# A change to a kernel

A Trainium2 kernel in Tile. Each change is traced through the code before it is run; then its result is given, and at the end why.

## The inputs

From the reference program:

~~~python
D_MODEL = 1024
BATCH = 1
SEQ = 512
DEPTH = 2
GRID_W = 64
CTX_LEN = 256
HEAD_DIM = 64
ROPE_BASE = 10000.0
EPS = 1e-6
NEG_INF = -1e30
Q_BLOCK = 128
MLA_HEADS = 8
MLA_NOPE = 64
MLA_ROPE = 32
MLA_V = 64
MLA_Q_RANK = 256
MLA_KV_RANK = 128
MLA_IN = MLA_Q_RANK + MLA_KV_RANK + MLA_ROPE
NA_HEADS = 8
NA_KR_MAX = 8
NA_KC = 16
NA_CB = 16
NA_KB = 2 * NA_KC
SWA_HEADS = 16
SWA_KV_HEADS = 2
SWA_WINDOW = 128
SWA_BLOCK = 128
D_FF = (-(-8 * D_MODEL // 3) + 255) // 256 * 256
EVEN_IN = MLA_IN + 3 * NA_HEADS * HEAD_DIM
EVEN_OUT = MLA_HEADS * MLA_V + NA_HEADS * HEAD_DIM
ODD_IN = (SWA_HEADS + 2 * SWA_KV_HEADS) * HEAD_DIM
ODD_OUT = SWA_HEADS * HEAD_DIM
N_EVEN = (DEPTH + 1) // 2
N_ODD = DEPTH // 2
kernel_name = 'hybrid_mla_natten_swa_dit'
_drawn_inputs = setup_inputs
def setup_inputs(seed: int = 0) -> dict:
    key = jax.random.key(seed)
    ks = jax.random.split(key, 20)
    nrm = jax.random.normal
    f32 = jnp.float32
    return {
        'x': nrm(ks[0], (BATCH, SEQ, D_MODEL), f32),
        'c': nrm(ks[1], (BATCH, D_MODEL), f32),
        'ctx': nrm(ks[2], (BATCH, CTX_LEN, D_MODEL), f32),
        'c_ctx': nrm(ks[3], (D_MODEL,), f32),
        'mod_w': nrm(ks[4], (DEPTH, D_MODEL, 6 * D_MODEL), f32) * (0.5 * D_MODEL ** -0.5),
        'mod_b': nrm(ks[5], (DEPTH, 6 * D_MODEL), f32) * 0.02,
        'even_w_in': nrm(ks[6], (N_EVEN, D_MODEL, EVEN_IN), f32) * D_MODEL ** -0.5,
        'mla_q_norm': 1.0 + 0.02 * nrm(ks[7], (N_EVEN, MLA_Q_RANK), f32),
        'mla_kv_norm': 1.0 + 0.02 * nrm(ks[8], (N_EVEN, MLA_KV_RANK), f32),
        'mla_w_q_up': nrm(ks[9], (N_EVEN, MLA_Q_RANK, MLA_HEADS * (MLA_NOPE + MLA_ROPE)), f32) * MLA_Q_RANK ** -0.5,
        'mla_w_uk': nrm(ks[10], (N_EVEN, MLA_HEADS, MLA_KV_RANK, MLA_NOPE), f32) * MLA_NOPE ** -0.5,
        'mla_w_uv': nrm(ks[11], (N_EVEN, MLA_HEADS, MLA_KV_RANK, MLA_V), f32) * MLA_KV_RANK ** -0.5,
        'na_rel_bias': 0.2 * nrm(ks[12], (N_EVEN, NA_HEADS, 2 * NA_KR_MAX - 1, 2 * NA_KC - 1), f32),
        'even_w_out': nrm(ks[13], (N_EVEN, EVEN_OUT, D_MODEL), f32) * EVEN_OUT ** -0.5,
        'odd_w_in': nrm(ks[14], (N_ODD, D_MODEL, ODD_IN), f32) * D_MODEL ** -0.5,
        'swa_sinks': nrm(ks[15], (N_ODD, SWA_HEADS), f32),
        'odd_w_out': nrm(ks[16], (N_ODD, ODD_OUT, D_MODEL), f32) * ODD_OUT ** -0.5,
        'ffn_w_gate_up': nrm(ks[17], (DEPTH, D_MODEL, 2 * D_FF), f32) * D_MODEL ** -0.5,
        'ffn_w_down': nrm(ks[18], (DEPTH, D_FF, D_MODEL), f32) * D_FF ** -0.5,
        'final_norm': 1.0 + 0.02 * nrm(ks[19], (D_MODEL,), f32),
    }
def setup_inputs(seed=0):
    import zlib
    import numpy as np
    out = dict(_drawn_inputs(seed))
    spreads = {}
    factors = {'mla_q_norm': 8.0,
     'mla_kv_norm': 8.0,
     'na_rel_bias': 8.0,
     'swa_sinks': 28.791,
     'final_norm': 8.108}
    for name, (base, spread) in spreads.items():
        noise = np.random.default_rng([zlib.crc32(name.encode()), seed]).standard_normal(out[name].shape)
        drawn = base * np.exp(spread * noise) if base else spread * noise
        out[name] = jnp.asarray(drawn.astype(out[name].dtype))
    for name, factor in factors.items():
        out[name] = (out[name] * factor).astype(out[name].dtype)
    return out
~~~

## The kernel

This version passes the check below. Parts that the changes do not touch are left out, as marked.

~~~python
from collections import deque
from contextlib import ExitStack, contextmanager
import numpy as np
import concourse.bass as bass
from concourse import mybir
from concourse._compat import with_exitstack
F32 = mybir.dt.float32
F32R = mybir.dt.float32r
AF = mybir.ActivationFunctionType
ALU = mybir.AluOpType
P = 128
D = 1024
KT = D // P
NL = 512
NX = 256
NT = NL + NX
GW = 64
NBLK = 4
EPS = 1e-6
BIG = -1e30
NFF = 22
DIRECT = (2, 3)
FIRST_STEPS = (5, 10), (6, 12)
CHUNKS = ((0, 4), (4, 4), (8, 4), (12, 4), (16, 4), (20, 2)), ((0, 3), (3, 3), (6, 4), (10, 4), (14, 4), (18, 4))
MLA_SCALE = 96.0 ** -0.5
LOWEST = -3.0e38
LATS = slice(0, NL)
CTXS = slice(NL, NT)
HT = NT // 2
TOK1, TOK2 = slice(0, HT), slice(HT, NT)
BUFS = dict(b=24, part=4, st=12, wr=3, wh=3, wl=3, p=8, ph=4, pl=4, sm=10, nb=2)
SIZES = dict(b=3072, st=3072, p=3072, nb=3072, wr=4096, wh=4096, wl=4096, ph=2048, pl=2048, sm=96)
PBUFS = dict(s=3, t=2, o=1, d=2)
LAG = 1
EV = "dr"
QF = 0
LQ, EACH = 50, 0
NR = "nb"
PE_MODS = ((0, 1), (0, 0), (0, 4), (0, 5))
# ... lines 40 to 46 stand in the diff
VP = 0
TURN1, MANY = (0,), 0
RK, RQ, RL, SQ = (2, 0), (0, 0), (0, 0), 1
PT = (("p", "p", "p", "wr"), ("p", "p", "p", "wr"), ("p",))
COPY = ("vva", "vvva", "vva")
L3 = 50
SCHED = dict(schedule_with_timeline_sim=True)
TURN = ("ttd", "ttd", "td")
LOWER = 150
LOE = {(0, 2, 0): None, (0, 2, 1): None, (0, 5, 0): None, (0, 5, 1): 1, (1, 2, 0): None, (1, 2, 1): None, (1, 5, 0): None, (1, 5, 1): None}
# ... lines 57 to 63 stand in the diff
HB = 8
NEAR = (((0, 0, 256), (256, NL, NX)), ((256, 128, 192), (448, 64, 64), (0, NL, NX)),
        ((256, 256, 192), (448, 192, 64), (0, NL, NX)), ((0, 256, 512),))
NEAR_TILES = ((0, 1, 4, 5), (4, 5, 1, 6), (4, 5, 2, 7), (2, 3, 4, 5))
def pieces(c):
    cut = [(slice(max(c.start, x.start), min(c.stop, x.stop)), v) for v, x in enumerate((LATS, CTXS))]
    return [(x, v) for x, v in cut if x.start < x.stop]
def span(n):
    return max(0, n - 1), min(NBLK, n + 2)
@with_exitstack
def hybrid_kernel(ctx: ExitStack, tc, I, out):
    nc = tc.nc
    sb = ctx.enter_context(tc.tile_pool(name="sb"))
    ps = ctx.enter_context(tc.tile_pool(name="ps", bufs=1, space=bass.MemoryType.PSUM))
    dr = ctx.enter_context(tc.tile_pool(name="dr", bufs=1, space=bass.MemoryType.DRAM))
    count = [0]
    def T(tag, shape, dt=F32):
        count[0] += 1
        if tag not in SIZES:
            return sb.tile(shape, dt, tag=tag, name=f"{tag}_{count[0]}", bufs=BUFS.get(tag, 1))
        n = int(np.prod(shape[1:]))
        t = sb.tile([P, SIZES[tag] // (2 if dt == mybir.dt.bfloat16 else 4)], dt, tag=tag, name=f"{tag}_{count[0]}",
                    bufs=BUFS[tag])[: shape[0], :n]
        if len(shape) == 3:
            t = t.rearrange("p (a b) -> p a b", a=shape[1])
        return t
    def B(dt=F32, tag="b"):
        return T(tag, [P, NT], dt)
    def PS(tag):
        count[0] += 1
        return ps.tile([P, 512], F32, tag=tag, name=f"ps{tag}_{count[0]}", bufs=PBUFS[tag])
    ring = [0]
    def PG():
        ring[0] += 1
        return PS("stsdtsd"[ring[0] % 7])
    V, S, G, PE = nc.vector, nc.scalar, nc.gpsimd, nc.tensor
    def dma(o, i, eng=None):
        return (eng or nc.sync).dma_start(f(o), f(i))
    def f(ap):
        return ap.bitcast(F32) if ap.dtype == F32R else ap
    silu, marks = [], {}
    def behind(ins, *before):
        for x in before:
            tc.add_manual_dep(ins.ins, x.ins.name, mybir.DependencyInfo(mybir.DependencyClass.NoSync,
                              mybir.DependencyReason.DATA), reason="products in one run")
        return ins
    def in_turn(*ins):
        for a, b in zip(ins, ins[1:]):
            behind(b, a)
    def const(name, shape, dt=F32, eng=None):
        t = T(name if dt is F32 else "nb", shape, F32)
        dma(t, I[name], eng)
        if dt is F32:
            return t
        r = T(name + "_r", shape, dt)
        marks["cast"] = behind(S.copy(r, t), *silu)
        return r
    cond_col, pick = T("cond_col", [P, KT, 32]), T("pick", [P, 2])
    dma(cond_col, I["cond_col"])
    cond = T("cond", [P, 2, D])
    X = [B() for _ in range(KT)]
    for k in range(KT):
        load = dma(X[k][:, LATS], I["xc"][k, :, LATS], (nc.sync, S)[k % 2])
    silu.append(behind(S.activation(cond_col, cond_col, AF.Silu), load))
    ident_r = const("ident", [P, P], F32R, G)
    ident_cast = marks["cast"]
    dma(pick, I["pick"], G)
    modb = const("modb", [P, 96], eng=G)
    def load_cond(v, load, use):
        behind(dma(cond[:, v, :], I["cond"][v].partition_broadcast(P)), load)
        behind(S.activation(cond[:, v, :], cond[:, v, :], AF.Silu), use)
    ident = f(ident_r)
    eps = T("eps", [P, 1])
    V.memset(eps, EPS)
    ones = T("ones", [P, P])
    V.memset(ones, 1.0)
    zeros = T("zeros", [P, 1])
# ... lines 141 to 154 stand in the diff
                        w = two[:, k // 2 - 2] if k > 3 else T("nb", [P, 512])
                    else:
                        w = T("st", [P, 512]) if comp == 1 else T(("ph", "pl")[k // 2 % 2], [P, 512])
# ... lines 158 to 164 stand in the diff
            for v in range(2):
                r = MOD[l, comp, v][:, 2 * c : 2 * c + 2]
                at = l * 48 + comp * 8 + 2 * c
                V.scalar_tensor_tensor(r, d[:, :4].rearrange("p (m x) -> p m x", x=2)[:, :, v], one,
                                       modb[:, at : at + 2], op0=ALU.add, op1=ALU.add)
                for m in range(2):
                    MOD[l, comp, v, 2 * c + m] = r[:, m : m + 1]
            yield
    def mod_tile(l, comp, m, vecs):
        at, ts, one = l * 48 + comp * 8 + m, {}, float(comp in (1, 4))
        if late:
            w = late[0]()
            G.dma_start(w, I["mod_w"][at])
            for v in vecs:
                if (l, comp, v) not in MOD:
                    MOD[l, comp, v] = T(f"mod{l}{comp}{v}", [P, 8])
                    first[l, comp, v] = m
                V.tensor_tensor_reduce(out=T("p", [P, D], mybir.dt.bfloat16), in0=w, in1=cond[:, v, :], op0=ALU.mult, op1=ALU.add,
                                       scale=1.0, scalar=0.0, accum_out=MOD[l, comp, v][:, m : m + 1])
                if m == KT - 1:
                    a = first.get((l, comp, v), 0)
                    t = MOD[l, comp, v][:, a:]
                    V.scalar_tensor_tensor(t, t, one, modb[:, at + a - m : at + 1], op0=ALU.add, op1=ALU.add)
                    for k in range(a, KT):
                        MOD[l, comp, v, k] = MOD[l, comp, v][:, k : k + 1]
            yield
            return
        for v in vecs:
            if m == 0:
                MOD[l, comp, v] = T(f"mod{l}{comp}{v}", [P, 8])
            ts[v] = MOD[l, comp, v][:, m : m + 1]
            first[l, comp, v] = m + 1
        if dense[0]:
            rs, ws = [], []
            for i in range(2):
                w, c = T(("ph", "pl")[i], [P, 512]), slice(512 * i, 512 * i + 512)
                dma(w, I["mod_w"][at, :, c])
                if 0 in vecs:
                    junk = T("p", [P, 512], mybir.dt.bfloat16)
                    behind(V.tensor_tensor_reduce(out=junk, in0=w, in1=cond[:, 0, c], op0=ALU.mult, op1=ALU.add, scale=1.0,
                                                  scalar=ts[0] if i else 0.0, accum_out=ts[0]), *started)
                ws.append(w)
            if 0 in vecs:
                V.scalar_tensor_tensor(ts[0], ts[0], one, modb[:, at : at + 1], op0=ALU.add, op1=ALU.add)
                MOD[l, comp, 0, m] = ts[0]
                yield
            if 1 in vecs:
                tile[0] += 1
                by_dve = TURN1[tile[0] % len(TURN1)] if tile[0] < MANY else 0
                for i, w in enumerate(ws):
                    c = slice(512 * i, 512 * i + 512)
                    if by_dve:
                        V.tensor_tensor_reduce(out=T("p", [P, 512], mybir.dt.bfloat16), in0=w, in1=cond[:, 1, c], op0=ALU.mult,
                                               op1=ALU.add, scale=1.0, scalar=ts[1] if i else 0.0, accum_out=ts[1])
                        continue
                    rs.append(T("part", [P, 1]))
                    G.tensor_tensor(w, w, cond[:, 1, c], op=ALU.mult)
                    S.activation(w, w, AF.Identity, accum_out=rs[i])
                if rs:
                    V.tensor_tensor(ts[1], rs[0], rs[1], op=ALU.add)
                V.scalar_tensor_tensor(ts[1], ts[1], one, modb[:, at : at + 1], op0=ALU.add, op1=ALU.add)
                MOD[l, comp, 1, m] = ts[1]
                yield
            return
        w = T("wr", [P, D])
        dma(w, I["mod_w"][at])
        for v, t in ts.items():
            junk = T("pl", [P, D], mybir.dt.bfloat16)
            V.tensor_tensor_reduce(out=junk, in0=w, in1=cond[:, v, :], op0=ALU.mult, op1=ALU.add, scale=1.0, scalar=0.0,
                                   accum_out=t)
            V.scalar_tensor_tensor(t, t, one, modb[:, at : at + 1], op0=ALU.add, op1=ALU.add)
            MOD[l, comp, v, m] = t
            yield
    def component(l, comp):
        if (l, comp) in PE_MODS:
            yield from mods_pe(l, comp, PG if dense[0] else PQ)
            return
# ... lines 242 to 248 stand in the diff
        for comp in (2, 4, 3, 5):
            for m in range(KT):
                yield from mod_tile(1, comp, m, (0,))
    mods = all_mods()
    def bg(n=1):
        for _ in range(n):
            next(mods, None)
    def mod(*which):
        while which not in MOD:
            bg()
        return MOD[which]
    def load_w(src, kt, m, eng=None, tag=None, after=()):
        r = T("wr", [P, kt * m])
        dma(r, src)
        h, lo = (B(F32R, tag)[:, : kt * m] if tag else T(x, [P, kt * m], F32R) for x in ("wh", "wl"))
        behind(S.copy(h, r), *after[:1])
        behind((G if eng else V).tensor_tensor(lo, r, f(h), op=ALU.subtract), *after[1:])
        return tuple(x.rearrange("p (k m) -> p k m", k=kt) for x in (h, lo))
    def mm3(outs, w, mov, first=True, last=True):
        wh, wl = w
        n = len(mov)
        begin = None
        for o, c in outs:
            for k, (mh, ml) in enumerate(mov):
                ins = PE.matmul(o, wh[:, k], mh[:, c], start=first and k == 0, stop=False)
                begin = begin or ins
                PE.matmul(o, wh[:, k], ml[:, c], start=False, stop=False)
                PE.matmul(o, wl[:, k], mh[:, c], start=False, stop=last and k == n - 1)
        return begin
    def banks(cols, get, rows=P):
        return [(get()[:rows, : c.stop - c.start], c) for c in cols]
    def PQ():
        return PS("d")
    outs = [0, None]
    def PO():
        if PBUFS["o"] > 1:
            return PS("o")[:, :NX]
        outs[0] += 1
        return outs[1][:, HALVES[outs[0] % 2]]
    def split(src, eng=None, dst=None):
        p, n = src.shape
        h, lo = dst or (B(F32R), B(F32R))
        marks["cast"] = S.copy(h[:p, :n], src)
        marks["split"] = (eng or V).tensor_tensor(lo[:p, :n], src, f(h[:p, :n]), op=ALU.subtract)
        return h, lo
    def spread(o, col):
        return PE.transpose(o, col, ident)
    def square_sum(acc, src, c, tag="p", eng=None):
        n = c.stop - c.start
        t = B(tag=tag)
        marks["square"] = S.activation(t[:, :n], src[:, c], AF.Square)
        if acc is None:
            return t
        marks["add"] = (eng or V).tensor_tensor(acc[:, :n], acc[:, :n], t[:, :n], op=ALU.add)
        return acc
    def rstd(acc, nfeat, c, r, get=PQ, tag="p"):
        n, accs = c.stop - c.start, [x for x in acc if x is not None] if type(acc) is list else [acc]
        m, d = n // P, get()
        col = T("sm", [P, 6, 2]).rearrange("p a b -> p (a b)")[:, :m]
        for j, a in enumerate(accs):
            for i in range(m):
                x = PE.matmul(d[:, i : i + 1], a[:, i * P : (i + 1) * P], ones[:, :1], start=i + j == 0,
                              stop=j == len(accs) - 1, skip_group_check=True)
                marks["sum"] = behind(x, *([marks["sum"]] if i + j else []))
        marks["root"] = S.activation(col, d[:, :m], AF.Sqrt, bias=eps, scale=1.0 / nfeat)
        marks["diag"] = V.reciprocal(col, col)
        for i in range(0, n, 512):
            w = min(512, n - i)
            d = get() if r is not None else PS("o")
            for j in range(0, w, P):
                at = (i + j) // P
                marks["spread"] = spread(d[:, j : j + P], col[:, at : at + 1].to_broadcast([P, P]))
            if r is None:
                return d
            S.copy(r[:, c.start + i : c.start + i + w], d[:, :w])
    class Columns:
        def __init__(self, bank, start):
            self.bank, self.start = bank, start
        def __getitem__(self, at):
            return self.bank[:, at[1].start - self.start : at[1].stop - self.start]
    def rms(srcs, c, r, get=PQ, tag="p"):
# ... lines 330 to 332 left out
        rstd(acc, P * len(srcs), c, r, get, tag)
    def modulate(dst, src, k, r, l, comp, v, c, eng=None, after=()):
# ... lines 335 to 340 left out
    class Norm:
        def __init__(self, src, use, eng=None, order=range(KT), two=None):
            self.src, self.use, self.eng, self.acc, self.order, self.two, self.marks = src, use, eng, None, order, two, {}
        def add(self, k, c):
            if c is self.two:
                self.acc = self.acc if k else [None] * 4
                i = (k > 3) + (k > 5) + (k > 6)
                self.acc[i] = square_sum(self.acc[i], self.src[k], c, eng=(G, V)[min(i, 1)])
# ... lines 349 to 358 left out
    def modulated(src, l, comp, eng=None, two=None):
# ... lines 360 to 365 left out
    def rope(dst, src, tabs, swap, scale=1.0, tag="b", eng=None):
# ... lines 367 to 370 left out
        eng = eng or G
# ... lines 372 to 374 left out
    def finish_pair(po, dn, nq):
        rc = T("sm", [P, 6, 2])
        V.reciprocal(rc[:, :nq], dn[:, :nq])
        for q0, n in ((0, 4), (4, 2))[: 1 if nq == 4 else 2]:
            c, d, wide = slice(q0 * P, (q0 + n) * P), PS("t"), T("pl", [P, 512])
            S.copy(wide[:, : n * P].rearrange("p (q s x) -> p q s x", s=2, x=64),
                   rc[:, q0 : q0 + n].unsqueeze(3).to_broadcast([P, n, 2, 64]))
            for i in range(n):
                spread(d[:, i * P : (i + 1) * P], wide[:, i * P : (i + 1) * P])
# ... lines 384 to 400 left out
    def units_of(lanes):
        size = lambda unit: sum(len(qs) for _, _, qs in unit)
        full, rest = [[] for _ in lanes], []
        for i, (_, blocks, qs) in enumerate(lanes):
# ... lines 405 to 413 left out
            elif rest and size(rest[-1] + cur) <= 4:
# ... lines 415 to 450 left out
    def latent_lane(h, qs, blocks):
        sc = PS("s")
        for i, n in enumerate(qs):
            h.scores(sc[:, i * NX : (i + 1) * NX], n, CTXS)
        for i, n in enumerate(qs):
# ... lines 456 to 461 left out
            take(p, slice(w, w + NX), sc[:, i * NX : (i + 1) * NX], zeros.to_broadcast([P, NX]), h.start, h.mx(n))
            take(p, slice(0, w), s, h.bias(n), h.mx(n), h.mx(n))
            exps(p, slice(0, w + NX), h.mx(n), h.dn(n))
# ... lines 465 to 479 left out
    def context_lane(h, qs, blocks):
        sc, p = PS("s"), B(tag="p")
        for i, n in enumerate(qs):
            c = slice(i * NX, (i + 1) * NX)
            h.scores(sc[:, c], n, CTXS)
            take(p, c, sc[:, c], zeros.to_broadcast([P, NX]), -LOWEST, h.mx(n))
            exps(p, c, h.mx(n), h.dn(n))
            for j in range(2):
                blocks[n, 4 + j] = p[:, i * NX + j * P : i * NX + (j + 1) * P]
        yield True
    def job(lanes, use, then=None):
        all_blocks = [{} for _ in lanes]
        for (h, qs), blocks in zip(lanes, all_blocks):
            yield from (context_lane if qs[0] > 3 else latent_lane if h.reach else near_lane)(h, qs, blocks)
        yield False
        o = PO()
        yield from weighted(o, [(h.v, blocks, qs) for (h, qs), blocks in zip(lanes, all_blocks)])
        use(o)
        if then:
            beside(then)
    def pair_jobs(hs, po, ctx_q, then):
        for qs in (((4, 5),) if ctx_q else ()) + ((0, 1), (2, 3)):
            c = slice(qs[0] * P, qs[0] * P + NX)
# ... lines 503 to 527 left out
        while side_work and (gen is None or gen in side_work):
            step()
    rate, len_jobs = [(0, 0)], [1]
    def attend(jobs, lag=LAG):
        todo = deque()
        outs[1] = PS("o") if PBUFS["o"] == 1 else None
        for j in jobs:
# ... lines 535 to 540 left out
            for x in pattern:
# ... lines 542 to 544 left out
                elif x == "f":
                    front = front and next(j)
                elif back:
# ... lines 548 to 561 left out
    def put_q(ts, scale, hi=None, lo=None, after=()):
        def use(src, c):
            for side, t in enumerate(ts):
                r, x = slice(64 * side, 64 * side + 64), slice(64 - 64 * side, 128 - 64 * side)
                if scale is None:
                    behind((hi or S.copy)(t[r, c], src[r]), *after)
                    (lo or G).tensor_tensor(t[x, c], src[r], f(t[r, c]), op=ALU.subtract)
# ... lines 569 to 601 left out
    def project(src, use, cols=(LATS, CTXS), m=P, every=2, eng=None, w=None, get=PQ):
        w = w or load_w(src, KT, m, eng)
        for c in cols:
            o, _ = banks([c], get, m)[0]
# ... lines 606 to 612 left out
    def keys_of(v, side, mixed=None):
        def get(kt):
            t, i = (v, kt) if kt < 6 else (mixed, kt - 6)
            return t[:, i * P + 64 * side : i * P + 64 * side + 64]
        return get
# ... lines 618 to 643 left out
    def chunk(comp, c):
        o, ins = PM(), []
        for k in range(KT):
            if k % 2 == 0:
                w = T("st", [P, 512]) if comp == 1 else T(("ph", "pl")[k // 2 % 2], [P, 512])
                fetch(w, I["mod_wp"][PE_MODS.index((0, comp)), c, k // 2])
            g = slice(32 * (k % 4), 32 * (k % 4) + 32)
            ins.append(PE.matmul(o[g, :NX], cond_col[:, k], w[:, NX * (k % 2) : NX * (k % 2) + NX], start=k < 4, stop=k > 3))
        run(ins[0], ins[-1])
        return o
    def chunk_put(comp, c, o):
        t, d = T("p", [P, NX]), PM()
        marks["sums"] = S.copy(t, o[:, :NX])
# ... lines 657 to 665 left out
    def load_start(k):
        w = T("wr", [P, 512])
        load = fetch(w, I["w_start"][k])
        if k < 6:
            t = T(("wh", "wl")[k % 2], [P, 1024], F32R)
# ... lines 671 to 688 left out
    for comp in (0, 1):
# ... lines 690 to 705 left out
    for c in range(4):
# ... lines 707 to 732 left out
        if c == 1:
            for k in range(KT):
                fetch(X[k][:, CTXS], I["xc"][k, :, CTXS])
# ... lines 736 to 753 left out
    def beside(gen):
        side_work.append(gen)
        return gen
    def nb_tiles(h):
        ts = [T("nb", [P, NT]) for i in range(2)]
        for i in range(2):
            dma(ts[i], I["nb"][h, i])
# ... lines 761 to 769 left out
    def gain(tiles, g0, col):
        for c in (LATS, CTXS):
            d, n = PQ(), c.stop - c.start
# ... lines 773 to 778 left out
    def gained(groups):
        d, m = PQ(), NT // P
        n = m * len(groups)
        col = T("sm", [P, 6, 2]).rearrange("p a b -> p (a b)")[:, :n]
        for i, (tiles, _) in enumerate(groups):
            acc = None
            for t in tiles:
                s = B()
                if SQ:
                    G.tensor_tensor(s, t, t, op=ALU.mult)
# ... lines 789 to 795 left out
        for i, (tiles, _) in enumerate(groups):
# ... lines 797 to 800 left out
        for i, (tiles, g0) in enumerate(groups):
# ... lines 802 to 804 left out
    rope0 = T("rope0", [P, 2, NL])
    behind(dma(rope0, I["rope0"]), marks["start"])
# ... lines 807 to 809 left out
    def projections():
        for p in range(2):
            yield from project(I["w_in0"][p], put_q(sets[p][0], 0.125), get=PG)
            yield from project(I["w_in0"][p + 4], put_k(sets[p][1], KC[0]), get=PG)
        for x in AFTER:
            if x in "012":
                lat_raw[int(x)] = B()
                yield from project(I["w_in0"][8 + int(x)], put(lat_raw[int(x)]), get=PG)
            elif x == "k":
                kr.append(B())
                yield from project(I["w_kr"], put_rope(kr[0], rope0, SWAP8, 32, tag="p"), m=32, get=PG)
            else:
                raws.append(B(tag="p"))
                i = int(x) - 5
                yield from project(I["w_in0"][(2, 6, 3, 7)[i]], put(raws[i], scale=(0.125, 1.0)[i % 2]), get=PG)
    def split_pair(p):
        tag = ("b", "st")[p - 2]
        q, k = raws[2 * p - 4 : 2 * p - 2]
        how = S.copy, G.tensor_copy, V.tensor_copy
        sets.append((new_q(tag), new_k(tag)))
        put_q(sets[p][0], None, how[RQ[p - 2]], (G, V)[RL[p - 2]])(q, slice(0, NT))
        yield
        put_k(sets[p][1], KC[1], how[RK[p - 2]])(k, slice(0, NT))
        yield
# ... lines 834 to 838 left out
    def up(w, mov, use):
        for c in (LATS, CTXS):
            o = banks([c], PQ)
            mm3(o, w, mov)
            use(*o[0])
            yield
    VM, KR, QR, KA, QA, ready = [], [], [], [], ([], []), []
    kn, qn, wu = [], [], {}
    ROPE, NOPE, USED = (slice(64, 96), slice(32, 64)), (slice(0, 64), slice(64, 128)), (slice(0, 96), slice(0, 128))
    def latent_norms():
        groups = [(lat_raw[2:], 2), (lat_raw[:2], 0)]
        yield from gained(groups)
        wu["ckv"], wu["cq"] = groups
    def mla_prepare():
        wu["kv"] = load_w(I["w_ukv"], 2, 512, G)
        w = load_w(I["w_qr"], 2, 256, G)
        wu["qn"] = load_w(I["w_qn"], 2, 512, G)
        KR.extend(split(kr[0][:32, :NT], V))
        yield
        yield from pair_ups(0)
        for i in range(2):
            t = B()
            yield from up(cut(w, i * P, P), wu["cq"], put_rope(t, rope0, SWAP8, scale=MLA_SCALE, eng=V if "r" in EV and i == 0 else None))
            QR.append(split(t, V))
            if i == 0:
                ready.append(latent_operands(0))
    def pair_ups(p):
        kn.append(B())
        qn.append(B())
        wk = wu["kv"]
        yield from up(cut((wk[0][:, 0:1], wk[1][:, 0:1]), p * P, P), wu["ckv"], put(kn[p]))
        yield from up(cut(wu["qn"], p * P, P), wu["cq"], put(qn[p], scale=MLA_SCALE))
        if p % 2 == VP:
            yield from values(p - VP)
    def values(p):
        VM.extend(B() for _ in range(2))
        wk = wu["kv"]
        for t in range(0, 6, 2):
            o = PQ()
            for i in range(2):
                tok = slice((t + i) * P, (t + i + 1) * P)
                three(o[:, i * NX : (i + 1) * NX], [x[:, tok] for x in wu["ckv"][0]],
                      [x[:, 1, p * P : p * P + NX] for x in wk], True, True)
            for j in range(2):
                copy(VM[p + j][:, t * P : (t + 2) * P].rearrange("p (t c) -> p t c", c=P),
                     o.rearrange("p (t j c) -> p t j c", t=2, j=2)[:, :, j])
            yield
    def latent_operands(h):
        p, s = divmod(h, 2)
        r, u = NOPE[s], USED[s]
        rr = slice(32 * (h % 4), 32 * (h % 4) + 32)
        if p < 2:
            if p == 0:
                KA.append([T("st", [P, NT], F32R) for _ in range(2)])
            QA[s].append([T("st", [P, NT], F32R) for _ in range(2)])
            for t in [*(KA[s] if p == 0 else ()), *QA[s][p]] if s else ():
                (V if "z" in EV else G).memset(f(t[:32]), 0.0)
            if p == 0:
                for i in range(2):
                    V.tensor_copy(KA[s][i][ROPE[s]], KR[i][:32])
        (ka, kc), (qa, qb) = KA[s], QA[s][p % 2]
        for x, (hi, lo) in ((kn[p], (ka, kc)), (qn[p], (qa, qb))):
            S.copy(hi[r], x[r])
            (V if "l" in EV and p < 1 else G).tensor_tensor(lo[r], x[r], f(hi[r]), op=ALU.subtract)
        for t, x in zip((qa, qb), QR[h // 4]):
            if "d" in EV:
                dma(t[ROPE[s]], x[rr])
            else:
                G.dma_start(t[ROPE[s]], x[rr])
        def scores(o, q, keys):
            q = slice(q * P, (q + 1) * P)
            PE.matmul(o, qa[u, q], ka[u, keys], start=True, stop=False)
            PE.matmul(o, qb[u, q], ka[u, keys], start=False, stop=False)
            PE.matmul(o, qa[u, q], kc[u, keys], start=False, stop=True)
        return scores
    VX = []
    def mix():
        t = B()
        for i in range(2):
            VX.append(t[:, 2 * P * i : 2 * P * i + 2 * P])
# ... lines 919 to 930 stand in the diff
            po = B()
            sums, mins = T("sm", [P, 6, 2]), T("sm", [P, 6, 2])
            hs = []
            for s in range(2):
                t1, ks = sets[p]
                hs.append(Head(s, stacked_scores(t1[s], ks[s]), keys_of(VN[p], s, VX[p]), None, nb_tiles(2 * p + s), -LOWEST, sums, mins))
            yield from pair_jobs(hs, po, True, finish(po, sums, 6))
            while len(sets) < min(p + 2, 4):
                step()
            ON.append(po)
    i = 0
    for _ in projections():
        i += 1
        bg(int(i * DBG) - int(i * DBG - DBG))
    dense[0] = False
    attend(na_jobs())
    drain()
    def in_rows(src, dst=None):
        h, lo = dst or (B(F32R), B(F32R))
        half_blocks = lambda x: x[:, LATS].rearrange("p (n r c) -> p r n c", n=GW // HB, c=HB)
        rows = lambda x: x[:, LATS].rearrange("p (r n c) -> p r n c", n=GW // HB, c=HB)
        S.copy(rows(h), half_blocks(src))
        S.copy(h[:, CTXS], src[:, CTXS])
        V.tensor_tensor(rows(lo), half_blocks(src), rows(f(h)), op=ALU.subtract)
        V.tensor_tensor(lo[:, CTXS], src[:, CTXS], f(h[:, CTXS]), op=ALU.subtract)
        return h, lo
    OM, O = [], []
    def mla_jobs():
        phase[0], lower[0] = 1, LOWER
        rate[0] = STEPS[1], BG[0][4]
        ready.append(latent_operands(1))
        for h in range(8):
            p, s = divmod(h, 2)
            if s == 0:
                g = beside(pair_ups(p + 1)) if p < 3 else None
                po = B()
                sums, mins = T("sm", [P, 6, 2]), T("sm", [P, 6, 2])
            yield from head_jobs(Head(s, ready[h], keys_of(VM[p], s), lambda n: (0, 4), lambda n: zeros.to_broadcast([P, NL]),
                                      -LOWEST, sums, mins), po, finish(po, sums, 6) if s else None)
            if s == 0 and g:
                drain(g)
            if h < 6:
                ready.append(latent_operands(h + 2))
            if h == 6:
                O.extend(in_rows(o) for o in ON)
            if s == 1:
                OM.append(po)
    attend(mla_jobs())
    drain()
    dense[0] = True
    late.append(lambda: T("rope0", [P, D]))
    H = []
    for k in range(KT):
        t = B()
        dma(t, I["xn"][k])
        H.append(t)
    O += [in_rows(o, (B(F32R, "st"), B(F32R, "st"))) for o in OM]
    def add_residual(m, o, l, comp, v, c, dst=None, base=None):
        base = base or H[m]
        if c is TOK2:
            for x, v in pieces(c):
                ins = add_residual(m, o[:, x.start - HT : x.stop - HT], l, comp, v, x, dst, base)
            return ins
        g = mod(l, comp, v, m)
        return V.scalar_tensor_tensor((dst or base)[:, c], o, g, base[:, c], op0=ALU.mult, op1=ALU.add)
    def fetched(m, c, tag="p"):
        t = B(tag=tag)
        G.dma_start(t[:, c], home[m][:, c])
        return t
    ahead, soon = {}, []
    def kept_w(src, m):
        if 2 < m < 6:
            soon.append(load_w(I["w_in1"][(8, 9, 0)[m - 3]], KT, P))
        return ahead[m]
    def keep_groups(k0, kc):
        n = NT // (kc * P)
        for a in range(0, KT, n):
            z = min(a + n, KT)
            r, t = T("wr", [P, n * kc * P]), [T("nb", [P, NT], F32R) if a == 0 else B(F32R, "st") for _ in range(2)]
            c = slice(0, (z - a) * kc * P)
            dma(r[:, c].rearrange("p (m c) -> p m c", m=z - a),
                I["w_dn"][0, a:z, :, k0 * P : (k0 + kc) * P].rearrange("m p c -> p m c"))
# ... lines 1013 to 1015 left out
    def output(src, mov, l, comp, streams, norm, units, dst=None, keep=False, base=None, wait=0):
        rest, kept, done = iter(()), [], []
        for i, (c, v) in enumerate(streams):
# ... lines 1019 to 1022 left out
            for m in range(KT):
# ... lines 1024 to 1028 left out
                if i and norm.two:
                    behind(ins, *(own[x] for x in {2: ("sum",), 4: ("spread",)}.get(m, ())))
                    before = before + [own["diag"]] if m == 2 else before
                done.append(behind(add_residual(m, o[0][0], l, comp, v, c, dst and dst[m], base and base(m, c)), *before))
                if c is TOK1:
                    G.dma_start(home[m], H[m])
# ... lines 1035 to 1049 left out
    def combined(src, l, comp, c1, c2):
# ... lines 1051 to 1054 left out
        def unit(tag):
            if not room.get(tag):
# ... lines 1057 to 1059 left out
        def modulated_to(t, src, k, r, c, at, after=()):
# ... lines 1061 to 1110 left out
        return Norm(src, use, G if l else None, (0, 4, 1, 5, 2, 6, 3, 7)), ops, sums
    def parts(t, h, lo, after=()):
# ... lines 1113 to 1116 left out
    output(lambda m: I["w_out0"][m], O, 0, 2, ((TOK2, 0), (TOK1, 0)), norm, BG[2])
    def product(o, w, x, first=False):
        for k in range(4):
            wh, wl = (y[:, k * P : k * P + P] for y in w)
            xh, xl = x[k]
            PE.matmul(o, wh, xh, start=first and k == 0, stop=False, skip_group_check=not first)
            PE.matmul(o, wh, xl, start=False, stop=False, skip_group_check=not first)
            PE.matmul(o, wl, xh, start=False, stop=k == 3, skip_group_check=not first)
    class Pair:
        def __init__(self, l, j, ops, cs, tag, after=()):
# ... lines 1127 to 1129 left out
        def weights(self):
            h = [slice(0, 512), slice(512, 1024)]
            g, u = T("wr", [P, D]), T("wr", [P, D])
            dma(g, I["w_gu"][self.l, self.j, 0])
            dma(u, I["w_gu"][self.l, self.j, 1])
            two = lambda: (T("wh", [P, D], F32R), T("wl", [P, D], F32R))
# ... lines 1136 to 1167 left out
        def tail(self):
# ... lines 1169 to 1172 left out
            for c in (self.c2, self.c1) if self.w > NX else (slice(0, 2 * self.w),):
                V.tensor_tensor(self.s[:, c], self.s[:, c], self.t[:, c], op=ALU.mult)
                parts(self.s[:, c], *(x[:, c] for x in self.dst))
    def first_pairs(l, ops, cs, tags, own):
        panels = [(j, i) for j in range(DIRECT[l]) for i in range(2)]
        tiles = [([B(F32R, tags[j]) for _ in range(2)], B(tag="p")) for j in range(DIRECT[l])]
        ws = {}
        def half(ns, second):
            for n in ns:
                if n not in ws:
                    ws[n] = load_w(I["w_gu"][l, panels[n][0], panels[n][1]], KT, P,
                                   after=(own["square"], own["add"]) if n == 2 else ())
            c, a, os = cs[second], (("11", "21"), ("12", "22"))[second], [PG()[:, : cs[0].stop] for _ in ns]
            for x, k in enumerate((0, 4, 1, 5, 2, 6, 3, 7)):
                for n, o in zip(ns, os):
                    after = when.pop(len(steps), ())
                    steps.append(behind(three(o, [y[:, k] for y in ws[n]], ops[a[k // 4]][k % 4], x == 0, x == 7)[0], *after))
# ... lines 1190 to 1208 left out
    def ffn(l, ops, sums, cs, tags, own, more, down, final):
        for ci, (k0, kc) in enumerate(CHUNKS[l]):
            hs, last = [], None
            ahead.clear()
            for j in range(k0, k0 + kc):
# ... lines 1214 to 1218 left out
                elif j >= DIRECT[l]:
# ... lines 1220 to 1229 left out
            src = lambda m: I["w_dn"][l, m, :, k0 * P : (k0 + kc) * P]
# ... lines 1231 to 1235 left out
            if ci < len(CHUNKS[l]) - 1:
                for m in range(KT):
                    down(m, lambda: ahead.get(m) or load_w(src(m), kc, P), hs)
# ... lines 1239 to 1241 left out
    norm1, A = modulated(new, 1, 0, G, LATS)
    def down0(m, w, hs):
# ... lines 1244 to 1248 left out
        G.dma_start(home[m], t)
# ... lines 1250 to 1261 left out
    dma(rope1, I["rope1"])
    mask = T("nb", [P, 384])
    dma(mask, I["swa_mask"])
# ... lines 1265 to 1268 left out
    def swa_queries(p, every=1, get=PQ):
        q, sets[p] = B(), new_q()
        yield from project(I["w_in1"][p], put_rope(q, rope1, SWAP16, scale=0.125), (LATS,), every=every, get=get)
# ... lines 1272 to 1283 left out
    for i in range(2):
        beside(project(None, kv_use[i], (CTXS,), w=kv[i], get=PG))
# ... lines 1286 to 1305 left out
    def swa_jobs():
        for p in range(8):
# ... lines 1308 to 1312 left out
            yield from pair_jobs(hs, po, False, swa_finish(p, po, sums, mins))
# ... lines 1314 to 1316 left out
    for p in range(1, 8):
        beside(swa_queries(p))
# ... lines 1319 to 1323 left out
    rate[0] = STEPS[2], 0
# ... lines 1325 to 1333 left out
    output(lambda m: I["w_out1"][m], O, 1, 2, ((HALVES[1], 0), (HALVES[0], 0)), norm, (0, 0), wait=1)
# ... lines 1335 to 1339 left out
    def final1(src, hs):
# ... lines 1341 to 1352 left out
        def factors(col):
            d = PS("o")[:, :NX]
# ... lines 1355 to 1362 left out
        def square(m, c, sq):
            t = B(tag="p")[:, :NX]
# ... lines 1365 to 1368 left out
            return [(G if m < 4 else V).tensor_tensor(sq[-1], sq[-1], t, op=ALU.add)][m < 4 :]
        for c in HALVES:
            sq, turn = [], []
            for m in range(KT):
                if c is HALVES[0]:
                    kept.append(ahead.get(m) or load_w(src(m), len(hs), P, None, "b"))
                elif m == 2:
                    last, col, ins = root(first, PQ())
                    turn.append(ins)
                elif m == 3:
                    d, last = factors(col)
                elif m > 4:
                    turn += outputs(d, HALVES[0], (2 * m - 10, 2 * m - 9), (nc.sync,))
                o = PG()[:, :NX]
# ... lines 1383 to 1393 left out
        _, col, ins = root(sq, PQ())
# ... lines 1395 to 1408 left out
def _arrange(a):
# ... lines 1410 to 1418 left out
    w = [a["mod_w"][l, :, c * D : c * D + D].reshape(4, 2, P, 4, NX).transpose(3, 0, 2, 1, 4) for l, c in PE_MODS]
    r["mod_wp"] = np.stack(w).reshape(-1, 4, 4, P, 512)
# ... lines 1421 to 1439 left out
    tiles = []
# ... lines 1441 to 1447 left out
    none = np.zeros((8, P, NX), np.float32)
    r["nb"] = np.stack([np.concatenate([tiles[a], none, tiles[b]], axis=2) for a, b in ((0, 1), (3, 2))], axis=1)
# ... lines 1450 to 1468 left out
def kernel(**inputs):
# ... lines 1470 to 1472 left out
    from concourse import mybir as _mybir
    from concourse.bass_utils import run_bass_kernel_spmd as _run
# ... lines 1475 to 1485 left out
~~~

## The check

Each version is built for the chip and then run in the instruction-level simulator with its race detector on. The run must end, and the outputs must be finite and agree with the reference within bounds. A version can fail by a data race, a semaphore race, a deadlock, NaN or inf, wrong values, a read of memory that it has not written, or a refusal by the build. The simulator fills memory that was never written with NaN and refuses most reads of bytes that still belong to an earlier tile. Tile gives a tile its slot at its first write; tiles of one tag take their slots in the order in which the code first writes them, while other ready work may be reordered; a deadlock over slots is found when the kernel is built.

## Change 1, to the kernel above

~~~diff
--- before.py
+++ after.py
@@ -40,7 +40,7 @@
 KEEP = 1
 OUTQ = 1
 E1, EF = 1, 1
-ORDER = ("2", "n3", "m", "")
+ORDER = ("2s", "n3", "m", "")
 AFTER = "012k5678"
 DBG = 0.38
 KC = (0, 1, 0)
@@ -57,7 +57,7 @@
 PATTERN = ("fbsfbsfbbsfs",) * 3
 BG = ((0, 0, 0, 0, 0), (2, 3), (0, 0), (0, 0))
 FIRST = 2000
-STEPS = ((2, 3, 4, 4), 5, 3)
+STEPS = ((6, 4, 4, 4), 5, 3)
 HALVES = (slice(0, 256), slice(256, 512))
 SWAP8 = [(i // 16) * 16 + (i % 16 + 8) % 16 for i in range(32)]
 SWAP16 = [(i + 16) % 32 for i in range(32)]
@@ -141,14 +141,20 @@
     G.memset(zeros, 0.0)
     MOD, picks, started = {}, [], []
     dense, tile, late, first = [True], [-9], [], {}
-    def mods_pe(l, comp, get):
+    def mods_pe(l, comp, get, wide=None):
         one = float(comp in (1, 4))
         for v in range(2):
             MOD[l, comp, v] = T(f"mod{l}{comp}{v}", [P, 8])
         for c in range(4):
             o = get()
             for k in range(KT):
-                if k % 2 == 0:
+                if k % 4 == 0 and wide:
+                    ws = T(wide[k // 4], [P, 1024])
+                    for i in range(2):
+                        G.dma_start(ws[:, 512 * i : 512 * i + 512], I["mod_wp"][PE_MODS.index((l, comp)), c, k // 2 + i])
+                if wide:
+                    w = ws[:, 512 * (k // 2 % 2) : 512 * (k // 2 % 2) + 512]
+                elif k % 2 == 0:
                     if comp == 5:
                         if k == 4:
                             two = T("rope0", [P, 2, 512])
@@ -158,7 +164,7 @@
                     (G if comp == 5 else nc.sync).dma_start(w, I["mod_wp"][PE_MODS.index((l, comp)), c, k // 2])
                 g = slice(32 * (k % 4), 32 * (k % 4) + 32)
                 PE.matmul(o[g, :NX], cond_col[:, k], w[:, NX * (k % 2) : NX * (k % 2) + NX], start=k < 4, stop=k > 3)
-            t, d = T("p", [P, NX]), get()
+            t, d = T("wr" if wide else "p", [P, NX]), get()
             S.copy(t, o[:, :NX])
             for m in range(2):
                 behind(PE.matmul(d[:, 2 * m : 2 * m + 2], t[:, m * P : (m + 1) * P], pick, start=True, stop=True), *picks)
@@ -242,7 +248,7 @@
         for m in range(KT):
             yield from mod_tile(l, comp, m, (0, 1))
     def all_mods():
-        for comp in (2, 4, 3, 5):
+        for comp in (2, 3, 5):
             yield from component(0, comp)
         for comp in (1, 0):
             yield from component(1, comp)
@@ -919,12 +925,14 @@
             v = VN[len(VX) - 1]
             for r, c in ((slice(0, 64), slice(2 * P, 4 * P)), (slice(64, 128), slice(0, 2 * P))):
                 G.tensor_copy(VX[-1][r], v[r, c])
+    def scales():
+        yield from mods_pe(0, 4, PQ, ("wh", "wl"))
     def na_jobs():
         for p in range(4):
             if p == 3:
                 lower[0] = L3
             for x in ORDER[p]:
-                beside(split_pair(int(x)) if x in "23" else {"n": latent_norms, "m": mla_prepare}[x]())
+                beside(split_pair(int(x)) if x in "23" else {"n": latent_norms, "m": mla_prepare, "s": scales}[x]())
             rate[0] = STEPS[0][p], BG[0][p]
             if p % 2 == 0:
                 mix()
~~~

### Trace

1. The hunks in order:
 - `ORDER[0]` goes from "2" to "2s", adding a side generator in pair 0.
 - `STEPS[0]` goes from (2,3,4,4) to (6,4,4,4), a pacing change only.
 - `mods_pe` gains `wide`. Weights then come as two [P,1024] F32 tiles, tags "wh" and "wl", each filled by two G DMAs.
 - The inner load test becomes `if wide / elif k % 2 == 0`.
 - The scratch tile `t` takes tag "wr" when wide, else "p".
 - `all_mods` loses comp 4, so its layer-0 list is 2, 3, 5.
 - `scales` is added and runs `mods_pe(0, 4, PQ, ("wh", "wl"))`; `na_jobs` maps "s" to it.

2. Does the wide path index correctly? At k=0, `ws = T("wh")`, and i=0,1 read source rows `k // 2 + i` = 0,1 into columns 0..511 and 512..1023. k=0,1 take offset 0, and k=2,3 take 512*(1%2)=512. At k=4, `T("wl")` takes rows 2,3; k=4,5 take offset 0 (2%2), and k=6,7 take 512. The narrow path used row `k // 2` for k, so the products are the same. Within each 512 half, `NX * (k % 2)` is unchanged. Every column read was written by the two DMAs.

3. Sizes and legality. SIZES gives "wh" and "wl" 4096 bytes, which is 1024 F32 and exactly filled. "wr" is also 4096 bytes and `t` uses 256 columns. No pool grows. The G DMA goes DRAM to SBUF with no cast, which SWDGE allows. The operands stay plain F32, and the matmul writes [32, 256] F32 per quadrant, 1 KiB inside one bank. k<4 start the four quadrants and k>3 end them. The Trainium skill's PSUM page gives the zero region as bank by written quadrant, so the four groups stay apart.

4. Could the new "wh"/"wl" tiles starve against `mla_prepare`? It holds `wu["kv"]`, `w` and `wu["qn"]`, three of three slots in each tag, for a long time. `scales` is appended at p=0 and `mla_prepare` only at p=2. The body of `step` is left out. If the list is served from the front, `scales` (4 yields) ends before "n", "3" and "m". Printed lines show no holder of these slots between the projections and "m". The bank `o` is released by `S.copy` before the next trip, and tag "d" has two banks. Nothing here fails on the printed lines.

5. Are the comp 4 columns ready for their readers? `mods_pe` sets `MOD[l, comp, v, 2 * c + m]` for c=0..3, so all eight per v are written. `drain()` after `attend(na_jobs())` empties the side list, ahead of the layer-0 FFN modulation. `cond_col`, `pick` and `modb` were loaded at the start. No missing name arises.

6. Next, removing comp 4 from `all_mods` shifts what follows it. The list is consumed in the dense phase by `bg(int(i * DBG) - int(i * DBG - DBG))` inside `for _ in projections()`, and `BG[0]` is all zero afterwards. How many `bg` calls are there? `projections` runs `project` 4 times for the pairs, 3 for "012", once for "k" and 4 for "5678": 12 in all. The body of `project` is partly left out. Its default is `every=2` over KT=8 for two column ranges; at one yield per two k that would be 8 yields per projection, 96 in total. int(96*0.38) = 36.

7. Is 36 consistent with the version that passes? The dense `mod_tile` branch yields once for v=0 and once for v=1, so a component of 8 tiles gives 16. `mods_pe` gives 4. The old order 2, 4, 3 gives 16+4+16 = 36, exactly the end of comp 3, and the 37th call would enter comp 5. The zero rates in `BG[2]`, used by the output that precedes the layer-0 FFN, agree with comps 3 and 4 being done by then. The count leans on the unseen body of `project`, so it is strongly suggested but not proved.

8. With comp 4 gone, 2 and 3 take 32 calls. Calls 33 to 36 then run `mods_pe(0, 5, PG)` during the projections, with `dense[0]` still True. What does comp 5 touch? For k=0 and k=2 it takes `T("nb", [P, 512])`. At k=4 it runs `two = T("rope0", [P, 2, 512])`. "rope0" is not in BUFS, so it has one slot.

9. Who owns that slot then? `rope0 = T("rope0", [P, 2, NL])` is loaded before the projections. It is read by `put_rope(kr[0], rope0, ...)` and later, in `mla_prepare` (p=2 of `na_jobs`), by `put_rope(t, rope0, SWAP8, scale=MLA_SCALE, ...)` for both i. The first tile is released only after those last reads, so the comp 5 DMA into `two` has to wait for them.

10. Can `mla_prepare` go ahead meanwhile? In trip c=0 the matmuls at k=4..7 wait for `two`, so `S.copy(t, o[:, :NX])` waits, and so does the first write of `t = T("p", [P, NX])`. The second bank `d = get()` also waits. Slots of a tag are given in code order of first writes, so every later "p" tile waits behind `t`, including the softmax tiles. The four trips call `PG` eight times, and the ring "stsdtsd" has length 7, so tag "d" is among the stalled banks. The `PQ` banks of `latent_norms` and `mla_prepare` use tag "d" and come later in code order.

11. Does reordering of ready work open the cycle? `two` needs rope0 free; rope0 needs the rotations in `mla_prepare`; these need a "d" bank from `PQ`; and that bank comes after comp 5's stalled "d" bank, whose first write needs `two`. No edge is optional, so the slots form a cycle that the build would find. In the passing order comp 5 is reached after MLA, when rope0's reads are over; `late.append(lambda: T("rope0", [P, D]))` reuses the same slot at that point.

12. If the hidden body yields less often, comp 5 stays late, and comp 3 merely advances by the four calls that comp 4 used. That case looks harmless.

13. Weighing. The wide indexing, slot sizes and readiness of comp 4 all close. The leading fault is comp 5 pulled forward into the lifetime of the single "rope0" slot, a cycle on every schedule if the dense phase gives more than 32 background steps; the arithmetic points to 36. The forecast is a deadlock over slots at build time, with the doubt resting on the unseen yields of `project`.

Verdict before the run: it deadlocks (chance of passing: 27 in 100).

### Result

The version deadlocked.

~~~text
DeadlockException: Deadlock detected!
Tile rope0_344_1663 (needed by I-1664, InstDMACopy from kernel.py::164) is waiting for a slot of tag 'rope0' of pool 'sb' (bufs=1); all of that tag's slots are held by rope0_173_688.
Tile st_474_2211 (needed by I-2217, InstTensorCopy from kernel.py::573) is waiting for a slot of tag 'st' of pool 'sb' (bufs=12); all of that tag's slots are held by st_161_652, st_162_653, st_163_654, st_164_655, st_165_656, st_166_657, st_167_658, st_168_659, st_169_660, st_170_661, st_171_662, st_172_663.
Tile nb_376_1821 (needed by I-1823, InstDMACopy from kernel.py::101) is waiting for a slot of tag 'nb' of pool 'sb' (bufs=2); all of that tag's slots are held by nb_366_1783, nb_367_1787.
Tile wh_408_1936 (needed by I-1937, InstDMACopy from kernel.py::154) is waiting for a slot of tag 'wh' of pool 'sb' (bufs=3); all of that tag's slots are held by wh_393_1870, wh_398_1892, wh_403_1914.
Tile wl_409_1943 (needed by I-1944, InstDMACopy from kernel.py::154) is waiting for a slot of tag 'wl' of pool 'sb' (bufs=3); all of that tag's slots are held by wl_394_1877, wl_399_1899, wl_404_1921.
If the tiles on a line above must be live at the same time, raise bufs= for their tag or give some of them another tag.
  line 1489, in kernel: with _tile.TileContext(nc, **SCHED) as tc:
~~~

## Trying a fix

Steps 8 to 11 found this fault: rope0_344 is `two` of component 5, rope0_173 the rotation table. The `st`, `nb`, `wh` and `wl` lines wait behind that cycle. Component 5 must not start during the projections; a guard there needs no count of hidden yields.

~~~diff
--- before.py
+++ after.py
@@ -950,5 +950,6 @@
     for _ in projections():
         i += 1
-        bg(int(i * DBG) - int(i * DBG - DBG))
+        if (0, 3, 1, KT - 1) not in MOD:
+            bg(int(i * DBG) - int(i * DBG - DBG))
     dense[0] = False
     attend(na_jobs())
~~~

The last tile of component 3 sets the guard's key, so background calls stop after 32 and component 5 starts after attention, as in the passing version. `scales` still supplies component 4. The risk left is its first real run: if the hidden `step` does not serve the list from the front, its `wh` and `wl` tiles could meet those of `mla_prepare`. That weighs little. Chance of passing: 84 in 100.

The patched version passed the check.

The run confirms that holding component 5 back during the projections cures the fault; the patched version was not run on a chip. `scales` and the new pacing stay. Given up is the chance for component 5 to overlap the projections. That it starts only after attention rests on left-out lines, and the pass does not show where it starts. Another place is the tag of `two`, at the price of room; no run tested that.

## Why change 1 failed

The deciding rule comes from the tile rules under "The check" and from the code: "rope0" is not in `BUFS`, so it has one slot, and a new tile gets it only after the old tile's last read. Before the change, component 4 used up background calls, so the background calls made during the projections likely ended with component 3 or before. After them the zero rates of `BG[0]` kept `two` behind `mla_prepare`.

On a chip. The build stops while the instructions are being ordered, so no program exists and nothing reaches a chip.

The trace in hindsight. Steps 8, 9 and 11 decided it, with the counts of steps 6 and 7 behind them. Step 10 went beyond the message, which names no "p" tile and no PSUM tag. Its ring count is loose: `project` also draws `PG` banks between the trips, so eight calls by component 5 do not by themselves show that tag "d" is among them. The waiting `scales` trips do fit that edge. Step 11's "No edge is optional" leans on the same bank, so the exact path by which `mla_prepare` is held behind `two` stays inferred. The printed `wh` and `wl` waits give one part of it: `mla_prepare` takes those tags later in the code than the waiting `scales` tiles.

Step 8 mentioned "nb" but did not follow it to `nb_tiles`, although the message prints a wait on that tag.

The doubt of step 12 is settled in part: the request for `two` shows that more than 32 calls were made. The exact 96 yields and 36 calls stay unproved, since the guard in the patched version works for any larger count. Step 4's contest for "wh" and "wl" did not become a fault of its own once component 5 was held back.

To carry over. When a component is removed from a generator that a fixed number of background steps consumes, recount which component those steps now reach. Check each tag it takes against tiles still live there, above all a tag with one slot.
